# A change to a kernel

A Trainium2 kernel in raw Bass. Each change is traced through the code before it is run; then its result is given, and at the end why.

## The inputs

From the reference program:

~~~python
D_MODEL = 1024
BATCH = 1
SEQ = 256
DEPTH = 1
DEC_BATCH = 8
DEC_SEQ = 8
PAST_LEN = 1024
PAGE_SIZE = 128
GLA_HEADS = 4
GLA_DK = D_MODEL // 2 // GLA_HEADS
GLA_DV = D_MODEL // GLA_HEADS
GLA_LOWRANK = 16
GLA_GATE_NORM = 16.0
GLA_CHUNK = 16
MOBA_HEADS = 8
MOBA_HD = 64
MOBA_BLOCK = 256
MOBA_TOPK = 3
MOBA_QCHUNK = 16
ROPE_THETA = 10000.0
N_EXPERTS = 32
TOP_K = 4
D_FF = D_MODEL
SWIGLU_LIMIT = 7.0
SWIGLU_ALPHA = 1.702
MOE_BLOCK = 128
EPS = 1e-6
GLA_KW = GLA_HEADS * GLA_DK
GLA_VW = GLA_HEADS * GLA_DV
MOBA_W = MOBA_HEADS * MOBA_HD
IN_SPLITS = (GLA_KW, GLA_KW, GLA_VW, GLA_VW, GLA_LOWRANK, MOBA_W, MOBA_W, MOBA_W, D_MODEL, D_MODEL)
IN_WIDTH = 2 * GLA_KW + 2 * GLA_VW + GLA_LOWRANK + 3 * MOBA_W + 2 * D_MODEL
kernel_name = 'hybrid_gla_moba_moe_decode_step'
_drawn_inputs = setup_inputs
def setup_inputs(seed: int = 0) -> dict:
    key = jax.random.key(seed)
    ks = jax.random.split(key, 32)
    n_pages = PAST_LEN // PAGE_SIZE
    n_used = DEC_BATCH * n_pages
    n_pool = n_used + (n_used + 3) // 4
    def nrm(k, shape, scale):
        return jax.random.normal(k, shape, jnp.float32) * scale
    D = D_MODEL
    return {
        'x_prompt': nrm(ks[0], (BATCH, SEQ, D), 1.0),
        'x_sample': nrm(ks[1], (DEC_BATCH, DEC_SEQ, D), 1.0),
        'cache_k': nrm(ks[2], (DEPTH, n_pool, PAGE_SIZE, MOBA_HEADS, MOBA_HD), 1.0),
        'cache_v': nrm(ks[3], (DEPTH, n_pool, PAGE_SIZE, MOBA_HEADS, MOBA_HD), 1.0),
        'state_gla': nrm(ks[4], (DEPTH, DEC_BATCH, GLA_HEADS, GLA_DK, GLA_DV), 1.0),
        'page_table': jax.random.permutation(ks[5], n_pool)[:n_used].reshape(DEC_BATCH, n_pages).astype(jnp.int32),
        'c_prompt': nrm(ks[6], (BATCH, D), 1.0),
        'c_sample': nrm(ks[7], (DEC_BATCH, D), 1.0),
        'w_ada': nrm(ks[8], (DEPTH, D, 6 * D), D ** -0.5),
        'b_ada': nrm(ks[9], (DEPTH, 6 * D), 0.01),
        'g_norm1': 1.0 + nrm(ks[10], (DEPTH, D), 0.02),
        'w_in': nrm(ks[11], (DEPTH, D, IN_WIDTH), D ** -0.5),
        'w_gla_a2': nrm(ks[12], (DEPTH, GLA_LOWRANK, GLA_KW), GLA_LOWRANK ** -0.5),
        'b_gla_a2': nrm(ks[13], (DEPTH, GLA_KW), 0.1),
        'g_gla_head': 1.0 + nrm(ks[14], (DEPTH, GLA_DV), 0.02),
        'w_proj_gla': nrm(ks[15], (DEPTH, GLA_VW, D), GLA_VW ** -0.5),
        'w_proj_moba': nrm(ks[16], (DEPTH, MOBA_W, D), MOBA_W ** -0.5),
        'w_out': nrm(ks[17], (DEPTH, D, D), D ** -0.5),
        'g_norm2': 1.0 + nrm(ks[18], (DEPTH, D), 0.02),
        'w_router': nrm(ks[19], (DEPTH, D, N_EXPERTS), D ** -0.5),
        'b_router': nrm(ks[20], (DEPTH, N_EXPERTS), 0.01),
        'w_gate_up': nrm(ks[21], (DEPTH, N_EXPERTS, D, 2 * D_FF), D ** -0.5),
        'b_gate_up': nrm(ks[22], (DEPTH, N_EXPERTS, 2 * D_FF), 0.01),
        'w_down': nrm(ks[23], (DEPTH, N_EXPERTS, D_FF, D), D_FF ** -0.5),
        'b_down': nrm(ks[24], (DEPTH, N_EXPERTS, D), 0.01),
        'g_final': 1.0 + nrm(ks[25], (D,), 0.02),
    }
def setup_inputs(seed=0):
    import zlib
    import numpy as np
    out = dict(_drawn_inputs(seed))
    spreads = {}
    factors = {'g_norm1': 2.721,
     'g_gla_head': 3.607,
     'b_gate_up': 38.225,
     'b_down': 55.177,
     'g_final': 7.639,
     'g_norm2': 3.526,
     'b_router': 6.247}
    for name, (base, spread) in spreads.items():
        noise = np.random.default_rng([zlib.crc32(name.encode()), seed]).standard_normal(out[name].shape)
        drawn = base * np.exp(spread * noise) if base else spread * noise
        out[name] = __import__('jax').numpy.asarray(drawn.astype(out[name].dtype))
    for name, factor in factors.items():
        out[name] = (out[name] * factor).astype(out[name].dtype)
    return out
~~~

## The kernel

This version passes the check below. Parts that the changes do not touch are left out, as marked.

~~~python
from contextlib import ExitStack
import concourse.bass as bass
from concourse import mybir
F32 = mybir.dt.float32
I32 = mybir.dt.int32
U32 = mybir.dt.uint32
ACT = mybir.ActivationFunctionType
ALU = mybir.AluOpType
AX = mybir.AxisListType.X
P = 128
D = 1024
KD = D // P
# ... lines 13 to 15 left out
TILES = ((0, 128), (128, 128), (256, 64))
# ... lines 17 to 29 left out
NE, TOPK = 32, 4
BT = 64
# ... lines 32 to 37 left out
SLOT = 4096
RING = 6
PRE = 4
# ... lines 41 to 88 left out
class Steps:
    def __init__(self, engine, sem):
        self.engine, self.sem, self.fixed, self.local, self.loop, self.per = engine, sem, 0, 0, None, 0
    def link(self, ins):
        ins.then_inc(self.sem, 1)
        self.local += 1
        done = self.fixed + self.local
        self.engine.wait_ge(self.sem, done if self.loop is None else self.loop * self.per + done)
# ... lines 97 to 101 left out
def decoder_layer(nc, x_prompt, x_sample, cache_k, cache_v, state_gla, page_table, c_prompt, c_sample,
                  w_ada, b_ada, g_norm1, w_in, w_gla_a2, b_gla_a2, g_gla_head, w_proj_gla, w_proj_moba,
                  w_out, g_norm2, w_router, b_router, w_gate_up, b_gate_up, w_down, b_down, g_final, consts,
                  y_prompt, y_sample, k_prompt, v_prompt, gla_prompt, k_sample, v_sample, gla_sample):
    with ExitStack() as ctx:
        def sb(name, shape, dt=F32):
            return ctx.enter_context(nc.sbuf_tensor(name, shape, dt))
        def sem(name):
            return ctx.enter_context(nc.semaphore(name))
        ring = sb("ring", [P, RING, SLOT])
        mem = sb("mem", [P, NMEM])
        late = ring[:, PRE:RING, :].rearrange("p a b -> p (a b)")
# ... lines 114 to 210 left out
        r0 = o + 5120
        lg = part(mem, r0, 3, NE)
        top = part(mem, r0 + 96, 3, 8)
        topf = part(mem, r0 + 120, 3, 8)
        oh = part(mem, r0 + 144, 3, TOPK, NE)
        pick = part(mem, r0 + 528, 3, NE)
        pos = part(mem, r0 + 624, 3, NE)
        cnt = part(mem, r0 + 720, NE)
        xtra = part(mem, r0 + 752, NE)
        xend = part(mem, r0 + 784, NE)
        nblk = part(mem, r0 + 816, 3, NE)
        col = part(mem, r0 + 912, 3, NE)
        lg_f = part(mem, r0 + 1772, T)
        rtmp = part(mem, m0 + 9216, 3, TOPK, NE)
        row_k = part(mem, m0 + 9600, 3 * TOPK)
        col_k = part(mem, m0 + 9612, 3 * TOPK)
        row_oh = part(mem, m0 + 5120, 3 * TOPK, BT)
        pair_oh = part(mem, m0 + 6656, 2, 3 * TOPK, NCOL)
        slot_oh, col_oh = pair_oh[:, 0], pair_oh[:, 1]
        slot1 = part(mem, m0 + 7904, 3, NCOL)
        sel = part(mem, m0 + 8060, NCOL)
        sel_e = part(mem, m0 + 8112, 2)
        hot = [part(mem, r0 + 2152, 3, BT), part(mem, r0 + 2344, 3, BT)]
        g_all = part(mem, m0 + 11776, 3, P)
        rtmp2 = part(mem, m0 + 10240, 3 * TOPK, NCOL)
        gates = part(mem, r0 + 1148, 3, TOPK)
        gsum = part(mem, r0 + 1160, 3)
        xcmp = part(mem, r0 + 1164, NX, NE)
        gate_p = part(mem, o + 2560, D)
        gate_s = part(mem, o + 3584, D)
        gate_x = part(mem, m0 + 8704, KD, NS_TOK)
        gfin = part(mem, g0 + 6144, D)
        gate_sl = part(mem, r0 + 2100, NCOL)
        spread = [part(mem, o, T), part(mem, o + T, T)]
        y_gated = part(mem, o + 2 * T, D)
        tok_row = const("scan")
        ssq = part(mem, r0 + 2092, 3)
        rinv = part(mem, r0 + 2095, 3)
        topi = sb("topi", [P, 3, 8], U32)
        tok_f = sb("tok_f", [P, NCOL])
        eid = sb("eid", [P, NX + 1], I32)
        ptab = sb("ptab", [P, NB * NPAGES], I32)
        ps = ctx.enter_context(nc.psum_tensor("ps", [P, 8, 512], F32))
        land = [sem(f"land{i}") for i in range(RING)]
        slot_used = sem("slot_used")
        s0_used = sem("s0_used")
        cst_in, vec_in, c_in, x_in_s, wsm_in, pt_in = (sem(n) for n in ("cst_in", "vec_in", "c_in", "x_land", "wsm_in", "pt_in"))
        dve_step, act_step, eps_sb = sem("dve_step"), sem("act_step"), sem("eps_sb")
        vecT_ps, vecT_sb, c_exp, c_silu, cT_ps, cT_sb = (sem(n) for n in ("vecT_ps", "vecT_sb", "c_exp", "c_silu", "cT_ps", "cT_sb"))
        xT_ps, xT_sb, sq_sb, ss_ps = (sem(n) for n in ("xT_ps", "xT_sb", "sq_sb", "ss_ps"))
        ada_ps, mod_rows, modT_ps, mod_done = (sem(n) for n in ("ada_ps", "mod_rows", "modT_ps", "mod_done"))
        hp_sb, h_done, hs_done, rms_sb = sem("hp_sb"), sem("h_done"), sem("hs_done"), sem("rms_sb")
        fm_ps, fm_sb, gr_sb, tm_ps, tm_sb = (sem(n) for n in ("fm_ps", "fm_sb", "gr_sb", "tm_ps", "tm_sb"))
        gla_d, gla_a, q128_sb = sem("gla_d"), sem("gla_a"), sem("q128_sb")
        kt_ps, kt_sb, km_sb, qm_sb, att_ps, att_sb, d_ps, s_new, o_part = (
            sem(n) for n in ("kt_ps", "kt_sb", "km_sb", "qm_sb", "att_ps", "att_sb", "d_ps", "s_new", "o_part"))
        o_sq, o_norm, ot_ps, ot_sb = (sem(n) for n in ("o_sq", "o_norm", "ot_ps", "ot_sb"))
        ms_ps, ms_max, ms_exp, mt_ps, mt_sb, mo_ps, mo_sb, mot_ps, mot_sb = (
            sem(n) for n in ("ms_ps", "ms_max", "ms_exp", "mt_ps", "mt_sb", "mo_ps", "mo_sb", "mot_ps", "mot_sb"))
        q_sb, kt2_ps, kt2_sb, cs_ps, cs_max, cs_exp, cp_ps, cp_a, cp_d, co_ps, co_sb, cot_ps, cot_sb = (
            sem(n) for n in ("q_sb", "kt2_ps", "kt2_sb", "cs_ps", "cs_max", "cs_exp", "cp_ps", "cp_a", "cp_d",
                             "co_ps", "co_sb", "cot_ps", "cot_sb"))
        pj_ps, pj_sb, sq2_sb, ss2_ps, rt_ps, h2t_ps, h2t_sb = (
            sem(n) for n in ("pj_ps", "pj_sb", "sq2_sb", "ss2_ps", "rt_ps", "h2t_ps", "h2t_sb"))
        lgf_ps, lgf_sb, picked, rank_ps, hot_sb, pair_sb, slots_ps, g_max, g_exp, route_done = (
            sem(n) for n in ("lgf_ps", "lgf_sb", "picked", "rank_ps", "hot_sb", "pair_sb", "slots_ps", "g_max", "g_exp",
                             "route_done"))
        v_land = [sem("v_land0"), sem("v_land1")]
        bias_in = sem("bias_in")
        xg_ps, xg_sb, xe_ps, xe_sb, glu_sb, sig_sb, act_sb, at_ps, at_sb, y_sb = (
            sem(n) for n in ("xg_ps", "xg_sb", "xe_ps", "xe_sb", "glu_sb", "sig_sb", "act_sb", "at_ps", "at_sb", "y_sb"))
        dve_moe, zero_sb, gfin_in, gate_x_sb, gall_ps, slots_sb = (
            sem(n) for n in ("dve_moe", "zero_sb", "gfin_in", "gate_x_sb", "gall_ps", "slots_sb"))
        spread_sb, comb_ps, gated_sb, sum_sb, last_ps, last_sb = (
            sem(n) for n in ("spread_sb", "comb_ps", "gated_sb", "sum_sb", "last_ps", "last_sb"))
        x3_sb, rms3_sb, rinv_sb, out_sb = ([sem(f"{w}{t}") for t in range(3)] for w in ("x3_sb", "rms3_sb", "rinv_sb", "out_sb"))
        turns = sem("turns")
        k_out, v_out, gs_out, y_stored = (sem(n) for n in ("k_out", "v_out", "gs_out", "y_stored"))
        N_ADA = [[0, 1, 2, 3], [7, 9, 11, 13], [15, 17, 19, 20]]
        N_GQ, N_GK, N_TM, N_GR = 4, 5, (6, 8, 10, 12, 14), (16, 18)
        N_S0, N_BA, N_CACHE, N_PROJ = 21, 23, 27, 43
        N_PRE = 48
        w_in2 = w_in[0]
        w2d = {N_GQ: (w_in2, C_GQ), N_GK: (w_in2, C_GK)}
        for c, c0 in enumerate((C_GV, C_GV + 512, C_MQ, C_MK, C_MV)):
            w2d[N_TM[c]] = (w_in2, c0)
        for c in range(2):
            w2d[N_GR[c]], w2d[N_BA + c], w2d[N_BA + 2 + c] = (w_in2, C_GR + 512 * c), (w_in2, C_BA + 512 * c), (w_in2, C_BB + 512 * c)
        for n, w, c0 in ((N_PROJ, w_proj_gla, 0), (N_PROJ + 1, w_proj_gla, 512), (N_PROJ + 3, w_out, 0), (N_PROJ + 4, w_out, 512)):
            w2d[n] = (w[0], c0)
        ada_of = {N_ADA[g][q]: (g, q) for g in range(3) for q in range(4)}
        landed, total = {}, [0] * PRE
        for n in range(N_PRE):
# ... lines 304 to 306 left out
            total[n % PRE] += 16 * (NPAGES if pages else 1)
            landed[n] = total[n % PRE]
        land0 = total + [0, 0]
# ... lines 310 to 324 left out
        def item(n):
            return ring[:, n % PRE, :].rearrange("p (a b) -> p a b", b=512)
        def wait_item(eng, n):
            eng.wait_ge(land[n % PRE], landed[n])
# ... lines 329 to 332 left out
        def _(sp):
# ... lines 334 to 345 left out
            def load(n):
                if n >= PRE:
                    sp.wait_ge(*used[n - PRE])
                if n in w2d:
                    w, c0 = w2d[n]
                    sp.dma_start(item(n), w[:, c0:c0 + 512].rearrange("(k p) n -> p k n", p=P)).then_inc(land[n % PRE], 16)
                elif n in ada_of:
                    g, q = ada_of[n]
                    sp.dma_start(ring[:, n % PRE, :].rearrange("p (k n) -> p k n", k=2),
                                 w_ada[0, 2 * P * q:2 * P * (q + 1), 2048 * g:2048 * (g + 1)].rearrange("(k p) n -> p k n", p=P)).then_inc(land[n % PRE], 16)
                elif n in (N_S0, N_S0 + 1):
                    b = 4 * (n - N_S0)
                    sp.dma_start(ring[:, n % PRE, :].rearrange("p (b n) -> p b n", n=DV),
                                 state_gla[0, b:b + 4].rearrange("b h k v -> k (b h) v")).then_inc(land[n % PRE], 16)
                else:
                    sp.dma_start(ring[:, n % PRE, :].rearrange("p (k n) -> p k n", n=D),
                                 w_proj_moba[0].rearrange("(k p) n -> p k n", p=P)).then_inc(land[n % PRE], 16)
            for n in range(N_S0 - 1):
                load(n)
            sp.wait_ge(tm_sb, 12)
            sp.dma_start(k_prompt[0, 0].rearrange("(a p) h d -> p a (h d)", p=P), rot[:, 1, 0:2, :]).then_inc(k_out, 16)
            sp.dma_start(k_sample[0].rearrange("b l h d -> (b l) (h d)"), rot[0:64, 1, 2, :]).then_inc(k_out, 16)
            load(N_S0 - 1)
            sp.wait_ge(tm_sb, 15)
            sp.dma_start(v_prompt[0, 0].rearrange("(a p) h d -> p a (h d)", p=P), mv_tok[:, 0:2, :]).then_inc(v_out, 16)
            sp.dma_start(v_sample[0].rearrange("b l h d -> (b l) (h d)"), mv_tok[0:64, 2, :]).then_inc(v_out, 16)
            for n in range(N_S0, N_S0 + PRE):
                load(n)
            sp.wait_ge(s_new, 2 * GH)
            sp.dma_start(gla_prompt[0, 0].rearrange("h k v -> k h v"), state).then_inc(gs_out, 16)
            for half in range(2):
                sp.wait_ge(s_new, 2 * GH + 8 * GH)
                n = N_S0 + half
                sp.dma_start(gla_sample[0, 4 * half:4 * half + 4].rearrange("b h k v -> k (b h) v"),
                             ring[:, n % PRE, :].rearrange("p (b n) -> p b n", n=DV)).then_inc(s0_used, 16)
                sp.wait_ge(s0_used, 16 * (half + 1))
            for n in range(N_S0 + PRE, N_CACHE):
                load(n)
            sp.wait_ge(pt_in, 16)
            def key_pages(b, par):
                n = N_CACHE + 2 * par
                for j in range(NPAGES):
                    page = sp.value_load(ptab[0:1, bass.ds(b * NPAGES + j, 1)], min_val=0, max_val=cache_k.shape[1] - 1)
                    sp.dma_start(item(n)[:, j, :], k_pages[bass.ds(page, 1)].rearrange("o s n -> s (o n)")).then_inc(land[n % PRE], 16)
            for b in range(2):
                sp.wait_ge(*used[N_CACHE + 2 * b - PRE])
                key_pages(b, b)
            with sp.Fori(1, NB // 2) as i:
                for par in range(2):
                    b = i * 2 + par
                    sp.wait_ge(kt2_ps, b * 8 - 8)
                    sp.sem_inc(turns, 1)
# ... lines 398 to 411 stand in the diff
            sp.wait_ge(cot_sb, NB + 1)
            sp.dma_start(gfin, g_final.rearrange("(o d) -> o d", o=1).to_broadcast([P, D])).then_inc(gfin_in, 16)
            sp.wait_ge(pj_sb, 24)
            for half in range(2):
                sp.dma_start(b_gu[32 * half:32 * half + 32, :], b_gate_up[0, :, 1024 * half:1024 * half + 1024]).then_inc(bias_in, 16)
            sp.wait_ge(zero_sb, 1)
            for half in range(2):
                sp.dma_start(y_out[1][64 * half:64 * half + NE, :], b_down[0, :, 512 * half:512 * half + 512]).then_inc(bias_in, 16)
            sp.wait_ge(hs_done, 2)
            sp.wait_ge(h_done, 2 * KD)
# ... lines 422 to 430 stand in the diff
                    e = i * 2 + par
                    expert_loads(e)
            sp.wait_ge(route_done, 1)
            n_extra = sp.value_load(eid[0:1, NX:NX + 1], min_val=0, max_val=NX)
            with sp.If(n_extra > 0):
# ... lines 436 to 442 stand in the diff
            for t in (0, 1, 2):
                t0, n = TILES[t]
                sp.wait_ge(out_sb[t], 1)
                out = y_prompt[0, t0:t0 + n, :] if t < 2 else y_sample.rearrange("b l d -> (b l) d")
                sp.dma_start(out, x_res[0:n, t, :]).then_inc(y_stored, 16)
            sp.wait_ge(gfin_in, 16)
            sp.wait_ge(y_stored, 48)
            sp.wait_ge(k_out, 32)
            sp.wait_ge(v_out, 32)
            sp.wait_ge(gs_out, 16)
            sp.wait_ge(s0_used, 32)
        @block.tensor
        def _(pe):
            mm = nc.tensor.matmul
            def tr(out, in_, n=P):
                return nc.tensor.transpose(out, in_, ident[0:n, 0:n])
            pe.wait_ge(cst_in, 16)
            pe.wait_ge(vec_in, 80)
            tr(ps[:, 0, 0:NVEC], vraw[0:NVEC, :], NVEC).then_inc(vecT_ps, 1)
            pe.wait_ge(x_in_s, 32)
            for k in range(KD):
                if k >= 3:
                    pe.wait_ge(xT_sb, k - 2)
                for t, (t0, n) in enumerate(TILES):
                    last = tr(ps[:, 2 + k % 3, t0:t0 + n], x_tok[0:n, t, k * P:(k + 1) * P], n)
                last.then_inc(xT_ps, 1)
            pe.wait_ge(c_silu, 1)
            for k in range(KD):
                last = tr(ps[:, 1, 16 * k:16 * k + 9], craw[0:9, k * P:(k + 1) * P], 9)
            last.then_inc(cT_ps, 1)
            pe.wait_ge(sq_sb, 8)
            for k in range(KD):
                last = mm(ps[:, 5, 0:T], ones, sq[:, k, :], start=k == 0, stop=k == KD - 1)
            last.then_inc(ss_ps, 1)
            def ada(g, q):
                if q == 0 and g:
                    pe.wait_ge(mod_done, g)
                elif q == 0:
                    pe.wait_ge(cT_sb, 1)
                wait_item(pe, N_ADA[g][q])
                w = ring[:, N_ADA[g][q] % PRE, :].rearrange("p (k n) -> p k n", k=2)
# ... lines 484 to 545 left out
            for j in range(8):
                which, p = divmod(j, 4)
# ... lines 548 to 560 left out
            def att_scores(u):
                t, h = divmod(u, GH)
# ... lines 563 to 568 left out
            def o_and_delta(u):
                t, h = divmod(u, GH)
# ... lines 571 to 606 left out
            def sample_out(h):
# ... lines 608 to 614 left out
                for a in range(2):
                    for j in range(4):
                        c = 2 * j + a
                        prior = ring[:, (N_S0 + c // 4) % PRE, ((c % 4) * GH + h) * DV:((c % 4) * GH + h + 1) * DV]
                        last = mm(ps[32 * j:32 * j + 32, 5 + u % 2, 0:DV], qm[:, h % 2, c, :], prior, start=False, stop=a == 1)
                last.then_inc(o_part, 1)
            def sample_deltas(h):
                pe.wait_ge(km_sb, h + 1)
                for i, c in enumerate(DELTAS):
                    rows = slice(32 * (c // 4), 32 * (c // 4) + 32)
# ... lines 625 to 627 left out
                    mm(ps[:, (8 * h + i) % 3, 0:DV], km[rows, h % 2, c % 4, :], v_tok[rows, 2, h * DV:(h + 1) * DV],
# ... lines 629 to 689 left out
            def cache_keys(b, half, par):
                nk = N_CACHE + 2 * par
                pe.wait_ge(land[nk % PRE], half * (16 * NPAGES) + landed[nk])
                for jj in range(2 * PAIRS):
                    p, f = divmod(jj, 2)
# ... lines 695 to 735 left out
            def project(n):
                which, m = divmod(n, KD)
# ... lines 738 to 744 left out
                w = ring[:, it % PRE, :].rearrange("p (k n) -> p k n", k=kc)
# ... lines 746 to 788 left out
                    pe.wait_ge(h_done, KD + 4 * a + j + 1)
                    last = mm(ps[32 * j:32 * j + 32, 5, 0:T], w_rt[:, 4 * a + j, :], hT[:, 4 * a + j, :], start=a == 0, stop=a == 1)
            last.then_inc(lgf_ps, 1)
            pe.wait_ge(lgf_sb, 1)
            for t, (t0, n) in enumerate(TILES):
                last = mm(ps[0:n, 6, NE * t:NE * t + NE], lg_f[:, t0:t0 + n], const("stack"), start=True, stop=True)
            last.then_inc(rt_ps, 1)
            for t, (t0, n) in enumerate(TILES):
                for f in range(2):
                    if 2 * t + f >= 4:
                        pe.wait_ge(h2t_sb, 2 * t + f - 3)
                    for q in range(4):
                        last = tr(ps[0:n, (2 * t + f) % 4, q * P:(q + 1) * P], hT[:, 4 * f + q, t0:t0 + n])
                    last.then_inc(h2t_ps, 1)
            pe.wait_ge(picked, 1)
            mm(ps[:, 4, 0:NE], const("before"), pick[:, 0, :], start=True, stop=True)
            for tt in range(3):
                nn, cols = TILES[tt][1], slice(NE * (tt + 1), 4 * NE)
                mm(ps[:, 4, cols], ones[0:nn, :], pick[0:nn, tt, None, :].to_broadcast([nn, 3 - tt, NE]), start=tt == 0, stop=False)
            for t in (2, 1):
                n = TILES[t][1]
                last = mm(ps[0:n, 4, NE * t:NE * t + NE], const("before")[0:n, 0:n], pick[0:n, t, :], start=False, stop=t == 1)
            last.then_inc(rank_ps, 1)
            def gather(par, n):
                pe.wait_ge(hot_sb, n + 1)
                for t, (_, rows) in enumerate(TILES):
                    for f in range(2):
                        last = mm(ps[64 * f:64 * f + 64, 0, :], hot[par][0:rows, t, :], h2_tok[0:rows, t, 512 * f:512 * f + 512],
                                  start=t == 0, stop=t == 2)
                last.then_inc(xg_ps, 1)
            def tokens_t(n):
                pe.wait_ge(xg_sb, n + 1)
                for j in range(4):
                    c0 = 2 * P * (j // 2) + j % 2
                    last = tr(ps[:, 1, j * P:(j + 1) * P], x_in[:, c0:c0 + 2 * P - 1:2])
                last.then_inc(xe_ps, 1)
            def gate_up_bias(par):
                for q in range(4):
                    rows = slice(32 * (q // 2), 32 * (q // 2) + 32)
                    mm(ps[64 * (q % 2):64 * (q % 2) + 64, 2 + q // 2, :], sel_e[rows, par:par + 1].to_broadcast([32, BT]),
                       b_gu[rows, 512 * (q % 2):512 * (q % 2) + 512], start=True, stop=False)
# ... lines 830 to 842 stand in the diff
                    last = tr(ps[:, 1, c * P:(c + 1) * P], act_m[:, c:c + 4 * P - 3:4])
                last.then_inc(at_ps, 1)
# ... lines 845 to 857 stand in the diff
                    rows = slice(64 * f, 64 * f + 64)
                    last = mm(ps[0:n, bank + f, :], spread[par][rows, t0:t0 + n], y_out[par][rows, :], start=True, stop=True)
                last.then_inc(done, 1)
            def expert(par, n):
                pe.wait_ge(y_sb, n)
                gather(1 - par, n + 1)
                pe.wait_ge(spread_sb, n)
# ... lines 865 to 877 stand in the diff
            gate_up_bias(0)
            tokens_t(0)
            gate_up(0, 16)
            gather(1, 1)
            pe.wait_ge(pair_sb, 1)
            for j in range(3 * TOPK):
                nn = TILES[j // TOPK][1]
                last = mm(ps[0:BT, 7, 0:2 * NCOL], row_oh[0:nn, j, :], pair_oh[0:nn, :, j, :], start=j == 0, stop=j == 3 * TOPK - 1)
            last.then_inc(slots_ps, 1)
            for t, (t0, n) in enumerate(TILES):
                last = tr(ps[:, 6, t0:t0 + n], g_all[0:n, t, :], n)
            last.then_inc(gall_ps, 1)
            pe.wait_ge(gate_x_sb, 1)
            for i in range(10):
                if i > 1:
                    pe.wait_ge(h2t_sb, i + 5)
                for q in range(4):
                    m, bank, cols = 4 * (i % 2) + q, 4 + i % 2, slice(q * P, (q + 1) * P)
                    if i < 2:
                        last = mm(ps[:, bank, cols], modT[:, 5, m, 0:1].to_broadcast([P, P]), ident, start=True, stop=True)
                    elif i < 4:
                        last = mm(ps[0:NS_TOK, bank, cols], gate_x[:, m, :], ident, start=True, stop=True)
                    else:
                        t0, n = TILES[(i - 4) // 2]
                        last = tr(ps[0:n, bank, cols], xT[:, m, t0:t0 + n])
                last.then_inc(h2t_ps, 1)
            pe.wait_ge(slots_sb, 1)
            combine(1, 0, 6, comb_ps)
            pe.wait_ge(h2t_sb, 16)
            combine(1, 1, 4, comb_ps)
            down(0, 16, 2)
            tokens_t(1)
# ... lines 910 to 916 stand in the diff
                expert(1, i * 2 + 3)
            expert(0, NE - 2)
            n = NE - 1
            pe.wait_ge(y_sb, n)
            pe.wait_ge(spread_sb, n)
# ... lines 922 to 928 stand in the diff
            n_extra = pe.value_load(eid[0:1, NX:NX + 1], min_val=0, max_val=NX)
            with pe.If(n_extra > 0):
                with pe.Fori(0, NX) as i:
                    with pe.If(i < n_extra):
                        n = i + NE
                        pe.wait_ge(y_sb, n)
# ... lines 935 to 942 stand in the diff
                        combine(0, 0, 4, comb_ps)
                        combine(0, 1, 6, comb_ps)
                        pe.wait_ge(gated_sb, n * 3 + 1)
                        pe.sem_inc(turns, 1)
                        combine(0, 2, 4, comb_ps)
                        pe.wait_ge(gated_sb, n * 3 + 3)
                    pe.nop()
            pe.wait_ge(y_sb, NE)
            pe.wait_ge(spread_sb, NE)
            pe.wait_ge(gated_sb, 3 * NE)
            for t in range(3):
                combine(1, t, (4, 6, 2)[t], last_ps)
        @block.scalar
        def _(act):
            a = nc.scalar
            act.wait_ge(c_in, 32)
            a.activation(cexp[0:9, :], craw[0:9, :], ACT.Exp, scale=-1.0).then_inc(c_exp, 1)
            for k in range(KD):
                act.wait_ge(xT_ps, k + 1)
                a.copy(xT[:, k, :], ps[:, 2 + k % 3, 0:T]).then_inc(xT_sb, 1)
            act.wait_ge(vecT_sb, 1)
            act.wait_ge(eps_sb, 1)
            act.wait_ge(ss_ps, 1)
            a.activation(rstd, ps[:, 5, 0:T], ACT.Sqrt, scale=1.0 / D, bias=eps).then_inc(rms_sb, 1)
            def shifted(shift, before):
                for k in range(KD):
                    act.wait_ge(hp_sb, before + k + 1)
                    a.activation(hT[:, k, 0:NP_TOK], hT[:, k, 0:NP_TOK], ACT.Identity, bias=modT[:, shift, k, 0:1]).then_inc(h_done, 1)
            shifted(0, 0)
            for n in range(13):
                act.wait_ge(fm_ps, n + 1)
                bank = ps[:, n % 3, 0:T]
                if n == 0:
                    a.copy(gaT[0:16, :], bank[0:16, :]).then_inc(fm_sb, 1)
                elif n < 5:
                    a.copy(gqT[:, n - 1, :], bank).then_inc(fm_sb, 1)
                elif n < 9:
                    a.copy(gkT[:, n - 5, :], bank).then_inc(fm_sb, 1)
                else:
                    h = n - 9
                    a.activation(elT[:, h, :], bank, ACT.Identity, bias=vT[:, V_BA2 + h:V_BA2 + h + 1]).then_inc(fm_sb, 1)
# ... lines 984 to 997 left out
            for n in range(21, 29):
                act.wait_ge(fm_ps, n + 1)
                which, p = divmod(n - 21, 4)
# ... lines 1001 to 1063 left out
            for j in range(6):
                t, f = divmod(j, 2)
# ... lines 1066 to 1118 left out
            for t in range(3):
                n = TILES[t][1]
                act.wait_ge(x3_sb[t], 1)
                a.activation(ring[0:n, 3 + t, 0:D], x_res[0:n, t, :], ACT.Square, accum_out=ssq[0:n, t:t + 1]).then_inc(rms3_sb[t], 1)
# ... lines 1123 to 1125 left out
        def _(dve):
# ... lines 1127 to 1231 left out
            for n in range(15):
                c, t = divmod(n, 3)
                rows = TILES[t][1]
                dve.wait_ge(tm_ps, n + 1)
                bank = ps[0:rows, 3 + t, :]
                if t == 2:
                    to = v_tok[0:rows, 2, 512 * c:512 * c + 512] if c < 2 else raw[0:rows, :] if c < 4 else mv_tok[0:rows, 2, :]
                    for f in range(2):
                        last = v.tensor_copy(to[:, 256 * f:256 * f + 256], ps[64 * f:64 * f + 64, 5, 0:256])
                    if c in (2, 3):
                        link(last)
                        bank = raw[0:rows, :]
                    else:
                        last.then_inc(tm_sb, 1)
                elif c < 2:
                    v.tensor_copy(v_tok[0:rows, t, 512 * c:512 * c + 512], bank).then_inc(tm_sb, 1)
                elif c == 4:
                    v.tensor_copy(mv_tok[0:rows, t, :], bank).then_inc(tm_sb, 1)
                if 2 <= c < 4:
                    x = bank.rearrange("p (h a d) -> p h a d", a=2, d=HD // 2)
                    r = rot[0:rows, c - 2, t, :].rearrange("p (h a d) -> p h a d", a=2, d=HD // 2)
                    cos = const("cos")[0:rows, None, 32 * t:32 * t + 32].to_broadcast([rows, MH, 32])
                    sin = const("sin")[0:rows, None, 32 * t:32 * t + 32].to_broadcast([rows, MH, 32])
                    s = tmp[0:rows, 0:256].rearrange("p (h d) -> p h d", d=32)
# ... lines 1256 to 1280 left out
            def new_state(u):
                t, h = divmod(u, GH)
# ... lines 1283 to 1288 left out
            def normed(u):
                t, h = divmod(u, GH)
# ... lines 1291 to 1345 left out
            for h in range(GH):
                u = 2 * GH + h
                for i, c in enumerate(DELTAS):
# ... lines 1349 to 1356 left out
                    s0 = ring[:, (N_S0 + c // 4) % PRE, ((c % 4) * GH + h) * DV:((c % 4) * GH + h + 1) * DV]
# ... lines 1358 to 1383 left out
            def queries(b):
                for hh in range(2):
                    rows = slice(64 * hh, 64 * hh + 64)
                    last = v.tensor_copy(qs[rows, :, 8 * hh:8 * hh + 8], mqT[rows, :, bass.ds(b * LS + NP_TOK, LS)])
                last.then_inc(q_sb, 1)
            def cache_max(b):
# ... lines 1390 to 1394 left out
                link(v.tensor_tensor(tmp[:, 0:NS_TOK], ps[:, 6, 0:NS_TOK], const("own")[:, bass.ds(b * NS_TOK, NS_TOK)], ALU.add))
# ... lines 1396 to 1420 left out
            def cache_out(b):
                dve.wait_ge(cot_ps, b + 1)
                for hh in range(2):
                    rows = slice(64 * hh, 64 * hh + 64)
                    src = ps[rows, 7, 0:P].rearrange("p (a r) -> p a r", r=32)[:, :, 8 * hh:8 * hh + 8]
                    last = v.tensor_copy(oTm[rows, :, bass.ds(b * LS + NP_TOK, LS)], src)
                last.then_inc(cot_sb, 1)
            def projected(n):
                which, m = divmod(n, KD)
# ... lines 1430 to 1494 left out
            def token_slots(par, n):
                for t, (_, rows) in enumerate(TILES):
                    v.tensor_scalar(hot[par][0:rows, t, :], const("iota")[0:rows, :], 1.0, slot1[0:rows, t, bass.ds(n, 1)], ALU.add, ALU.is_equal)
                v.tensor_copy(sel_e[:, par:par + 1], sel[:, bass.ds(n, 1)]).then_inc(hot_sb, 1)
# ... lines 1499 to 1514 left out
            v.scalar_tensor_tensor(pos, nblk, float(-BT), pos, ALU.mult, ALU.add)
            link(v.tensor_tensor(cnt, const("iota")[:, 0:NE], xtra, ALU.subtract))
            link(v.tensor_tensor(col, col, cnt[:, None, :].to_broadcast([P, 3, NE]), ALU.mult))
            v.tensor_tensor(rtmp, oh, pos[:, :, None, :].to_broadcast([P, 3, TOPK, NE]), ALU.mult)
            link(v.tensor_tensor(col, col, nblk, ALU.add))
            v.tensor_reduce(row_k.rearrange("p (t k) -> p t k", k=TOPK), rtmp, AX, ALU.add)
            link(v.tensor_tensor(col, col, xtra[:, None, :].to_broadcast([P, 3, NE]), ALU.add))
            link(v.tensor_tensor(rtmp, oh, col[:, :, None, :].to_broadcast([P, 3, TOPK, NE]), ALU.mult))
            v.tensor_tensor(row_oh, row_k[:, :, None].to_broadcast([P, 3 * TOPK, BT]), const("iota")[:, None, :].to_broadcast([P, 3 * TOPK, BT]), ALU.is_equal)
            link(v.tensor_reduce(col_k.rearrange("p (t k) -> p t k", k=TOPK), rtmp, AX, ALU.add))
            link(v.tensor_tensor(col_oh, col_k[:, :, None].to_broadcast([P, 3 * TOPK, NCOL]),
                                 const("iota")[:, None, 0:NCOL].to_broadcast([P, 3 * TOPK, NCOL]), ALU.is_equal))
            v.tensor_tensor(slot_oh, col_oh, const("tokno")[:, :, None].to_broadcast([P, 3 * TOPK, NCOL]), ALU.mult)
            link(v.scalar_tensor_tensor(rtmp2, row_k[:, :, None].to_broadcast([P, 3 * TOPK, NCOL]), 1.0, col_oh, ALU.add, ALU.mult))
            link(v.tensor_reduce(slot1[:, :, NE:NCOL], rtmp2[:, :, NE:NCOL].rearrange("p (t k) c -> p t c k", k=TOPK), AX, ALU.add))
            dve.wait_ge(g_exp, 1)
            for t, (t0, n) in enumerate(TILES):
                last = v.reciprocal(gsum[0:n, t:t + 1], gsum[0:n, t:t + 1])
            link(last)
            for t, (t0, n) in enumerate(TILES):
                last = v.tensor_scalar(gates[0:n, t, :], gates[0:n, t, :], gsum[0:n, t:t + 1], None, ALU.mult)
            link(last)
            for t0, t1, n in ((0, 2, P), (2, 3, NS_TOK)):
                js = slice(TOPK * t0, TOPK * t1)
                g = gates[0:n, t0:t1, :].rearrange("p t k -> p (t k)")[:, :, None]
                v.tensor_tensor(col_oh[0:n, js, :], col_oh[0:n, js, :], g.to_broadcast([n, TOPK * (t1 - t0), NCOL]), ALU.mult)
                last = v.tensor_tensor(rtmp[0:n, t0:t1].rearrange("p t k e -> p (t k) e"), oh[0:n, t0:t1].rearrange("p t k e -> p (t k) e"),
                                       g.to_broadcast([n, TOPK * (t1 - t0), NE]), ALU.mult)
            link(last)
            for t, (_, n) in enumerate(TILES):
                last = v.tensor_reduce(g_all[0:n, t, 0:NE], rtmp[0:n, t].rearrange("p k e -> p e k"), AX, ALU.add)
            link(last)
            v.tensor_copy(g_all[:, :, 64:64 + NE], g_all[:, :, 0:NE]).then_inc(pair_sb, 1)
            link(v.tensor_tensor(xcmp, xend[:, None, :].to_broadcast([P, NX, NE]),
                                 const("iota")[:, 0:NX, None].to_broadcast([P, NX, NE]), ALU.is_le))
            link(v.tensor_reduce(cnt[:, 0:NX], xcmp, AX, ALU.add))
            link(v.tensor_scalar(cnt[:, 0:NX], cnt[:, 0:NX], float(NE - 1), None, ALU.min))
            v.tensor_scalar(sel[:, NE:NE + NX], cnt[:, 0:NX], const("erow"), None, ALU.is_equal)
            link(v.tensor_copy(cnt[0:1, NX:NX + 1], xend[0:1, NE - 1:NE]))
            v.tensor_copy(eid[0:1, :], cnt[0:1, 0:NX + 1]).then_inc(route_done, 1)
            for b in range(T // 64):
# ... lines 1556 to 1562 stand in the diff
                dve.wait_ge(glu_sb, n + 1)
                v.scalar_tensor_tensor(lin, lin, 1.0, glu, ALU.add, ALU.mult).then_inc(dve_moe, 1)
                dve.wait_ge(dve_moe, n * 2 + 2)
# ... lines 1566 to 1572 stand in the diff
                n = TILES[t][1]
                g = (gate_s if t == 2 else gate_p)[0:n, :]
                return (v.tensor_tensor(y_gated[0:n, :].rearrange("p (f d) -> p f d", f=2), ps[0:n, bank:bank + 2, :],
                                        g.rearrange("p (f d) -> p f d", f=2), ALU.mult),
                        lambda: v.tensor_tensor(x_res[0:n, t, :], x_res[0:n, t, :], y_gated[0:n, :], ALU.add))
            def add_rows(t, bank, tiles):
                dve.wait_ge(comb_ps, tiles + 1)
                dve.wait_ge(sum_sb, tiles)
                first, second = summed(t, bank)
                first.then_inc(gated_sb, 1)
                dve.wait_ge(gated_sb, tiles + 1)
                second().then_inc(sum_sb, 1)
            token_slots(1, 1)
            activated(0)
            dve.wait_ge(slots_ps, 1)
            for half in range(2):
                rows = slice(BT * half, BT * half + BT)
                v.tensor_scalar(tok_f[rows, :], ps[0:BT, 7, 0:NCOL], float(FREE), None, ALU.add)
                v.tensor_copy(gate_sl[rows, :], ps[0:BT, 7, NCOL:2 * NCOL])
            dve.wait_ge(gall_ps, 1)
            dve.wait_ge(h2t_sb, 16)
            v.tensor_copy(spread[1], ps[:, 6, 0:T]).then_inc(slots_sb, 1)
            dve.wait_ge(slots_sb, 1)
            add_rows(0, 6, 0)
            add_rows(1, 4, 1)
            expert_rows(0, 0)
            add_rows(2, 6, 2)
            token_slots(0, 2)
            activated(1)
            add_rows(0, 4, 3)
            add_rows(1, 6, 4)
            dve.wait_ge(comb_ps, 3)
            expert_rows(1, 1)
            add_rows(2, 4, 5)
            with dve.Fori(0, NE // 2 - 1) as i:
                for par in range(2):
                    n = i * 2 + (2 + par)
                    token_slots(1 - par, n + 1)
                    activated(n)
                    add_rows(0, 6 - 2 * par, n * 3)
                    add_rows(1, 4 + 2 * par, n * 3 + 1)
# ... lines 1614 to 1649 left out
        def _(pool):
            g = nc.gpsimd
            pool.wait_ge(pt_in, 16)
            def value_pages(b, par):
                n = N_CACHE + 2 * par + 1
                for j in range(NPAGES):
                    page = pool.value_load(ptab[0:1, bass.ds(b * NPAGES + j, 1)], min_val=0, max_val=cache_k.shape[1] - 1)
                    pool.dma_start(item(n)[:, j, :], v_pages[bass.ds(page, 1)].rearrange("o s n -> s (o n)")).then_inc(v_land[par], 16)
            for b in range(2):
                pool.wait_ge(*used[N_CACHE + 2 * b + 1 - PRE])
# ... lines 1660 to 1668 left out
_INS = ['x_prompt', 'x_sample', 'cache_k', 'cache_v', 'state_gla', 'page_table', 'c_prompt', 'c_sample',
        'w_ada', 'b_ada', 'g_norm1', 'w_in', 'w_gla_a2', 'b_gla_a2', 'g_gla_head', 'w_proj_gla', 'w_proj_moba',
        'w_out', 'g_norm2', 'w_router', 'b_router', 'w_gate_up', 'b_gate_up', 'w_down', 'b_down', 'g_final']
# ... lines 1672 to 1685 left out
~~~

## The check

Each version is built for the chip and then run in the instruction-level simulator with its race detector on. The run must end, and the outputs must be finite and agree with the reference within bounds. A version can fail by a data race, a semaphore race, a deadlock, NaN or inf, wrong values, a read of memory that it has not written, or a refusal by the build. The simulator fills memory that was never written with NaN and refuses most reads of bytes that still belong to an earlier tile. The race detector takes semaphore waits and drains, with what follows from them, as order. Queue order serves between TensorE's matmuls and transposes, except in the row-tile case below; on another engine it does not order a compute instruction's write after an earlier compute instruction's read, whatever the distance. It also counts as data races, when nothing orders them, two engines on one PSUM bank and 32-partition quadrant, reads included; two matmuls from different row tiles of one tiling mode into one bank and quadrant; and two Pool instructions in which different Q7 cores both read or both write the same 16 partitions, the cores being counted from each operand's start partition. A wait on an engine's compute instruction covers its earlier compute instructions. Most reads of SBUF or PSUM bytes last written under another tensor's name are refused, padding included.

## Change 1, to the kernel above

~~~diff
--- before.py
+++ after.py
@@ -398,14 +398,16 @@
                     key_pages(b, par)
             for n in range(N_PROJ, N_PRE):
                 load(n)
+            def expert_half(e, h):
+                s, k = divmod(h, 2)
+                if s < PRE:
+                    rows = w_gate_up[0, bass.ds(e, 1), 2 * P * s:2 * P * (s + 1), :].rearrange("o (p k) n -> p (o k n)", p=P)
+                else:
+                    rows = w_down[0, bass.ds(e, 1), 4 * P * (s - PRE):4 * P * (s - PRE + 1), :].rearrange("o (p k) n -> p (o k n)", p=P)
+                sp.dma_start(ring[:, s, 2048 * k:2048 * k + 2048], rows[:, 2048 * k:2048 * k + 2048]).then_inc(land[s], 16)
             def expert_slot(e, s):
-                if s < PRE:
-                    sp.dma_start(ring[:, s, :],
-                                 w_gate_up[0, bass.ds(e, 1), 2 * P * s:2 * P * (s + 1), :].rearrange("o (p k) n -> p (o k n)", p=P)).then_inc(land[s], 16)
-                else:
-                    k = s - PRE
-                    sp.dma_start(ring[:, s, :],
-                                 w_down[0, bass.ds(e, 1), 4 * P * k:4 * P * (k + 1), :].rearrange("o (p k) n -> p (o k n)", p=P)).then_inc(land[s], 16)
+                expert_half(e, 2 * s)
+                expert_half(e, 2 * s + 1)
             for s in range(PRE):
                 sp.wait_ge(*used[N_PRE - PRE + s])
                 expert_slot(0, s)
@@ -422,9 +424,9 @@
             expert_slot(0, PRE)
             expert_slot(0, PRE + 1)
             def expert_loads(e):
-                for s in range(RING):
-                    sp.wait_ge(slot_used, e * RING + (s + 1 - RING))
-                    expert_slot(e, s)
+                for h in range(2 * RING):
+                    sp.wait_ge(slot_used, e * (2 * RING) + (h + 1 - 2 * RING))
+                    expert_half(e, h)
             expert_loads(1)
             with sp.Fori(1, NE // 2) as i:
                 for par in range(2):
@@ -436,7 +438,7 @@
                 with sp.Fori(0, NX) as i:
                     with sp.If(i < n_extra):
                         e = sp.value_load(eid[0:1, bass.ds(i, 1)], min_val=0, max_val=NE - 1)
-                        sp.wait_ge(slot_used, (i + NE) * RING)
+                        sp.wait_ge(slot_used, (i + NE) * (2 * RING))
                         for s in range(RING):
                             expert_slot(e, s)
                     sp.nop()
@@ -830,13 +832,13 @@
             def gate_up(n, weights):
                 pe.wait_ge(xe_sb, n + 1)
                 for s in range(PRE):
-                    pe.wait_ge(land[s], weights + land0[s])
                     w = ring[:, s, :].rearrange("p (k n) -> p k n", k=2)
                     for k in range(2):
+                        pe.wait_ge(land[s], weights + (land0[s] + 16 * k))
                         for q in range(4):
                             out = ps[64 * (q % 2):64 * (q % 2) + 64, 2 + q // 2, :]
                             last = mm(out, xeT[:, 2 * (s % 2) + k, s // 2, :], w[:, k, 512 * q:512 * q + 512], start=False, stop=s == 3 and k == 1)
-                    last.then_inc(slot_used, 1)
+                        last.then_inc(slot_used, 1)
             def down(n, weights, copied):
                 pe.wait_ge(act_sb, n + 1)
                 for c in range(4):
@@ -845,13 +847,15 @@
                 pe.wait_ge(xg_sb, copied)
                 pe.wait_ge(at_sb, n + 1)
                 for s in range(2):
-                    pe.wait_ge(land[PRE + s], weights)
                     w = ring[:, PRE + s, :].rearrange("p (k n) -> p k n", k=4)
                     for k in range(4):
+                        if k % 2 == 0:
+                            pe.wait_ge(land[PRE + s], weights + 8 * k)
                         for f in range(2):
                             last = mm(ps[64 * f:64 * f + 64, 0, :], actT[:, k, s, :], w[:, k, 512 * f:512 * f + 512],
                                       start=s == 0 and k == 0, stop=s == 1 and k == 3)
-                    last.then_inc(slot_used, 1)
+                        if k % 2:
+                            last.then_inc(slot_used, 1)
             def combine(par, t, bank, done):
                 t0, n = TILES[t]
                 for f in range(2):
@@ -865,13 +869,13 @@
                 for t in range(2):
                     pe.wait_ge(gated_sb, n * 3 + (t - 1))
                     combine(1 - par, t, 4 + 2 * ((1 - par + t) % 2), comb_ps)
-                down(n, (n + 1) * 16, n + 2)
+                down(n, n * 32 + 16, n + 2)
                 tokens_t(n + 1)
                 pe.wait_ge(gated_sb, n * 3 + 1)
                 pe.sem_inc(turns, 1)
                 combine(1 - par, 2, 4 + 2 * ((3 - par) % 2), comb_ps)
                 gate_up_bias(1 - par)
-                gate_up(n + 1, (n + 2) * 16)
+                gate_up(n + 1, n * 32 + 48)
             pe.wait_ge(bias_in, 64)
             pe.wait_ge(h2t_sb, 6)
             gather(0, 0)
@@ -910,7 +914,7 @@
             pe.wait_ge(gated_sb, 1)
             combine(1, 2, 6, comb_ps)
             gate_up_bias(1)
-            gate_up(1, 32)
+            gate_up(1, 48)
             expert(1, 1)
             with pe.Fori(0, NE // 2 - 2) as i:
                 expert(0, i * 2 + 2)
@@ -922,7 +926,7 @@
             for t in range(2):
                 pe.wait_ge(gated_sb, 3 * n + t - 1)
                 combine(0, t, 4 + 2 * t, comb_ps)
-            down(n, (n + 1) * 16, n + 1)
+            down(n, n * 32 + 16, n + 1)
             pe.wait_ge(gated_sb, 3 * n + 1)
             combine(0, 2, 4, comb_ps)
             pe.wait_ge(route_done, 1)
@@ -935,8 +939,8 @@
                         gather(0, n)
                         gate_up_bias(0)
                         tokens_t(n)
-                        gate_up(n, (n + 1) * 16)
-                        down(n, (n + 1) * 16, n + 1)
+                        gate_up(n, n * 32 + 16)
+                        down(n, n * 32 + 16, n + 1)
                         pe.wait_ge(y_sb, n + 1)
                         pe.wait_ge(spread_sb, n + 1)
                         pe.wait_ge(gated_sb, n * 3)
@@ -1556,7 +1560,7 @@
                 last = v.tensor_scalar(tok_row[:, 64 * b:64 * b + 64], const("iota"), 64.0 * b, None, ALU.add)
             link(last)
             def activated(n):
-                dve.wait_ge(slot_used, n * RING + PRE)
+                dve.wait_ge(slot_used, n * (2 * RING) + 2 * PRE)
                 v.tensor_scalar(glu, ps[:, 2, :], LIMIT, None, ALU.min).then_inc(glu_sb, 1)
                 v.tensor_scalar(lin, ps[:, 3, :], LIMIT, -LIMIT, ALU.min, ALU.max).then_inc(dve_moe, 1)
                 dve.wait_ge(dve_moe, n * 2 + 1)
@@ -1566,7 +1570,7 @@
                 dve.wait_ge(sig_sb, n + 1)
                 v.tensor_tensor(act_m, lin, sig, ALU.mult).then_inc(act_sb, 1)
             def expert_rows(par, n):
-                dve.wait_ge(slot_used, n * RING + RING)
+                dve.wait_ge(slot_used, n * (2 * RING) + 2 * RING)
                 v.tensor_copy(y_out[par], ps[:, 0, :]).then_inc(y_sb, 1)
                 v.tensor_scalar(spread[par], tok_row, tok_f[:, bass.ds(n, 1)], gate_sl[:, bass.ds(n, 1)], ALU.is_equal, ALU.mult).then_inc(spread_sb, 1)
             def summed(t, bank):
~~~

### Trace

1. The diff in order.
 - SP: `expert_half(e, h)` writes half a slot, `ring[:, s, 2048*k:2048*k+2048]`, adding 16 to `land[s]`. `expert_slot` now issues both halves.
 - SP: `expert_loads` runs 12 halves, waiting on `slot_used` in units of 12 per expert. The extra-block loop waits for `(i + NE) * 12`.
 - PE: `gate_up` waits on `land[s]` per k and increments `slot_used` per k. It uses PSUM banks 2 and 3.
 - PE: `down` waits at k = 0 and 2 and increments at k = 1 and 3. Its matmuls use bank 0.
 - PE: the `weights` arguments in `expert`, the prologue, the tail and the extra blocks change.
 - DVE: `activated` waits for `12n + 8` and `expert_rows` for `12n + 12`.

2. Halves and layout. For s < 4, `rows` has 2 rows of 2048 per partition, flattened as (o k n). Half 0 is k = 0, columns 0..2047, and half 1 is k = 1. `gate_up` views the slot with `k=2`, so `w[:, 0]` is exactly half 0. For s = 4 or 5, `rows` has 4 rows of 1024; half 0 holds k = 0, 1 and half 1 holds k = 2, 3. `down` waits at k = 0 and again at k = 2, which matches. `divmod(h, 2)` gives s = 0..5 for h = 0..11, so there is no index outside RING = 6. Source and destination are both 128 by 2048 fp32, and the slot's bytes are the same as before under the name `ring`.

3. Do the `slot_used` counts agree? `gate_up` gives 4 * 2 = 8 increments and `down` gives 2 * 2 = 4, so 12 per expert. PE order is gate_up(0), down(0), gate_up(1), down(1), and so on.
 - After gate_up(n) the count is 12n + 8, the value in `activated`. After down(n) it is 12n + 12, the value in `expert_rows`.
 - Load e = 1, h = 0 waits for 12 + 1 - 12 = 1, the use of expert 0's half 0. Its h = 11 waits for 12, the last half of down(0).
 - Load e = 16, h = 5 waits for 192 + 6 - 12 = 186 = 12*15 + 6. That is the sixth half consumed by gate_up(15), slot 2 k = 1.
 - Load e = 31, h = 11 waits for 372, the end of down(30).
 - Extra block i = 0 waits for 384 = 32 * 12.
 All agree, so each overwrite follows the read of the same half.

4. Do the totals in `land` agree? Each expert adds 32 to each of six semaphores.
 - gate_up(0, 16): k = 0 wants land0 + 16, k = 1 wants land0 + 32.
 - gate_up(1, 48): 48 and 64, which is 32*1 + 16 and 32*1 + 32.
 - expert(1, 1) calls gate_up(2, 80): 80 and 96. A middle call, n = 15, gives gate_up(16, 528): 528 and 544.
 - down(0, 16, 2), an unchanged line, waits for 16 at k = 0 and 16 + 8*2 = 32 at k = 2. down(31) waits for 1008 and 1024 = 32 * 32.
 - Extra block n = 32: 1040 and 1056.
 `land0` for slots 4 and 5 is 0, so `down` need not add it. Every threshold is reachable, and no deadlock comes from the arithmetic.

5. Does a loop cycle of waits arise? SP issues halves in the order PE consumes them. Half h of expert e needs only uses of expert e - 1, and PE needs only loads already permitted. For e = 1, h = 0 is permitted after the first k step of gate_up(0), which in turn needs only expert 0's loads. No cycle shows.

6. Which increment meets the intermediate threshold? Expert 0, slot 0: `expert_slot(0, 0)` calls `expert_half(0, 0)` and then `expert_half(0, 1)`, with nothing between them. Both are SP DMAs ending in `.then_inc(land[s], 16)` on the same `land[0]`. Before them `land[0]` stands at land0[0]. PE then runs `pe.wait_ge(land[s], weights + (land0[s] + 16 * k))` with weights = 16 and k = 0, so it asks for land0 + 16 while up to 32 increments are outstanding. The first matmuls read `w[:, 0, ...]`, which is half 0. The question is whether land0 + 16 implies that half 0 has landed.

7. Queue order is the only candidate. The Trainium skill's DMA page states that completion is not FIFO per issuing engine, and that two DMAs in flight sharing one semaphore let a later DMA's early engine completions fill the count of an earlier one. Each DMA here has 128 partitions, so 16 engines post one increment each. Thirteen from half 0 and three from half 1 make 16, or all sixteen from half 1. Taken as one increment of 16, either DMA could still meet the wait. Nothing printed orders half 1's increment after the PE wait.

8. Does the per-half `slot_used` wait close this later on? For e = 1, slot 0: half 0 is issued at `slot_used` 1 and half 1 at `slot_used` 2. The second depends on PE having used expert 0's half 1, not on expert 1's half 0 having landed. PE reaches 2 in gate_up(0) and its wait for land0 + 48 comes only in gate_up(1), so both DMAs are outstanding together ahead of the wait. The same holds for e = 16: thresholds 181 and 182, both passed in gate_up(15), before the wait for land0 + 528. In `down`, thresholds 12e - 3 and 12e - 2 are both passed in down(e - 1), with the wait at 32e + 16 afterwards. The ambiguity therefore exists in every expert and every slot, extra blocks included.

9. How did the previous form avoid it? It had one 16 per slot per expert, and the next load of that slot waited on a `slot_used` that PE raised after waiting for the earlier landing. So no second increment could be outstanding when a value was awaited. Other multi-DMA semaphores whose waits are printed, such as `bias_in` 64, `y_stored` 48 and `k_out` 32, are waited on at the full total. `s0_used` is awaited at 16 before the second DMA is issued. None of them has the new shape.

10. Remaining places. PSUM banks are unchanged, and the start and stop flags stay on the same matmuls. Moving `last.then_inc` inside the k loop attaches it to a real matmul. DVE still reads banks 2 and 3 after the eighth increment. The DMA operands keep one dtype and partition dim 0. Any use of `slot_used` or `land` in the left-out scalar and pool lines cannot be judged.

11. Forecast. The thresholds, layout and reuse waits are consistent. The fault is the half-way wait on `land[s]` with two DMAs in flight on that semaphore, first met for slot 0 of expert 0 at land0 + 16. A wait that either DMA's increment can meet is a semaphore race, and it does not depend on values or routing. The unordered read of half 0 follows from it, but the ambiguous wait is the root and should be the first report.

Verdict before the run: it fails with a semaphore race (chance of passing: 7 in 100).

### Result

The version failed with a semaphore race.

~~~text
SemaphoreRace: PE (I-3085) waits for semaphore $104 land4 >= 16, which can be met by SP (I-729) (incremented it to 16) and also by SP (I-730) (incremented it to 32): on hardware the wait may pass after either.
~~~

## Trying a fix

Steps 6 and 7 found this fault; the message shows it at `land4`, in `down(0, 16, 2)`, instead of slot 0: SP's I-729 and I-730 are the two halves of `expert_slot(0, PRE)`. Each half needs its own semaphore, in all six slots, with counts of 16 per expert.

~~~diff
--- before.py
+++ after.py
@@ -253,4 +253,5 @@
         ps = ctx.enter_context(nc.psum_tensor("ps", [P, 8, 512], F32))
         land = [sem(f"land{i}") for i in range(RING)]
+        land_hi = [sem(f"land_hi{i}") for i in range(RING)]
         slot_used = sem("slot_used")
         s0_used = sem("s0_used")
@@ -405,5 +406,5 @@
                 else:
                     rows = w_down[0, bass.ds(e, 1), 4 * P * (s - PRE):4 * P * (s - PRE + 1), :].rearrange("o (p k) n -> p (o k n)", p=P)
-                sp.dma_start(ring[:, s, 2048 * k:2048 * k + 2048], rows[:, 2048 * k:2048 * k + 2048]).then_inc(land[s], 16)
+                sp.dma_start(ring[:, s, 2048 * k:2048 * k + 2048], rows[:, 2048 * k:2048 * k + 2048]).then_inc((land, land_hi)[k][s], 16)
             def expert_slot(e, s):
                 expert_half(e, 2 * s)
@@ -835,5 +836,5 @@
                     w = ring[:, s, :].rearrange("p (k n) -> p k n", k=2)
                     for k in range(2):
-                        pe.wait_ge(land[s], weights + (land0[s] + 16 * k))
+                        pe.wait_ge((land, land_hi)[k][s], weights if k else weights + land0[s])
                         for q in range(4):
                             out = ps[64 * (q % 2):64 * (q % 2) + 64, 2 + q // 2, :]
@@ -851,5 +852,5 @@
                     for k in range(4):
                         if k % 2 == 0:
-                            pe.wait_ge(land[PRE + s], weights + 8 * k)
+                            pe.wait_ge((land, land_hi)[k // 2][PRE + s], weights)
                         for f in range(2):
                             last = mm(ps[64 * f:64 * f + 64, 0, :], actT[:, k, s, :], w[:, k, 512 * f:512 * f + 512],
@@ -870,5 +871,5 @@
                     pe.wait_ge(gated_sb, n * 3 + (t - 1))
                     combine(1 - par, t, 4 + 2 * ((1 - par + t) % 2), comb_ps)
-                down(n, n * 32 + 16, n + 2)
+                down(n, (n + 1) * 16, n + 2)
                 tokens_t(n + 1)
                 pe.wait_ge(gated_sb, n * 3 + 1)
@@ -876,5 +877,5 @@
                 combine(1 - par, 2, 4 + 2 * ((3 - par) % 2), comb_ps)
                 gate_up_bias(1 - par)
-                gate_up(n + 1, n * 32 + 48)
+                gate_up(n + 1, (n + 2) * 16)
             pe.wait_ge(bias_in, 64)
             pe.wait_ge(h2t_sb, 6)
@@ -915,5 +916,5 @@
             combine(1, 2, 6, comb_ps)
             gate_up_bias(1)
-            gate_up(1, 48)
+            gate_up(1, 32)
             expert(1, 1)
             with pe.Fori(0, NE // 2 - 2) as i:
@@ -927,5 +928,5 @@
                 pe.wait_ge(gated_sb, 3 * n + t - 1)
                 combine(0, t, 4 + 2 * t, comb_ps)
-            down(n, n * 32 + 16, n + 1)
+            down(n, (n + 1) * 16, n + 1)
             pe.wait_ge(gated_sb, 3 * n + 1)
             combine(0, 2, 4, comb_ps)
@@ -940,6 +941,6 @@
                         gate_up_bias(0)
                         tokens_t(n)
-                        gate_up(n, n * 32 + 16)
-                        down(n, n * 32 + 16, n + 1)
+                        gate_up(n, (n + 1) * 16)
+                        down(n, (n + 1) * 16, n + 1)
                         pe.wait_ge(y_sb, n + 1)
                         pe.wait_ge(spread_sb, n + 1)
~~~

Each semaphore now has one expert DMA outstanding: the next on it follows a `slot_used` count that PE raises after its wait for the previous one. Expert n needs 16 * (n + 1), plus `land0[s]` only for first halves, because `land_hi` starts at zero. Six more semaphores must fit beside the printed ones, within the 256 on the core, of which some are reserved. A left-out use of `land`, or a fault hidden behind this one, remains a risk; the printed counts agree, so a pass is likely. Chance of passing: 88 in 100.

The patched version passed the check.

The pass confirms that one semaphore per half, with thresholds of 16 per expert, leaves no wait that either half can meet; no chip ran the patched version. The patch cures the fault in all six slots and keeps half-slot loading and release, for six more semaphores. "Each half needs its own semaphore" is too strong: waiting for a slot's full total would also close the race, but would give up starting on the first half.

## Why change 1 failed

The Trainium skill's DMA page gives the deciding rule: DMA completion is not FIFO per issuing engine, so of two DMAs in flight on one semaphore, the later one's engine completions can fill the earlier one's count.

Before the change there was one DMA per slot, and the next load of that slot followed a `slot_used` that PE raised after its wait.

A chip would be harmed too: PE could multiply with bytes of half 0 that have not landed (not run).

The trace in hindsight. Steps 6 to 8 decided it; steps 7 and 8 each contain one claim that goes too far, named below.

Step 11 is false in "first met for slot 0 of expert 0 at land0 + 16": the message reports `land4 >= 16`, the k = 0 wait of `down(0, 16, 2)`. By the Trainium skill's DMA page a completion increment lands only after every earlier write from its engine. `pe.wait_ge(bias_in, 64)` stands before `gate_up(0, 16)`, and SP issues the four `bias_in` DMAs, each of 32 rows and so over all 16 engines, after both halves of slots 0 to 3 of expert 0. Those halves have therefore landed before PE waits for them, and step 8's "every expert and every slot" is false for them; it holds for slots 4 and 5 of expert 0 and for the later experts. This fits the report at `land4`, though the message does not show how the detector passed over slots 0 to 3.

By the same rule step 7's "or all sixteen from half 1" is no danger: on each engine half 1's increment lands after half 0's writes, so all sixteen would mean that half 0 had landed. A mix such as thirteen and three is the danger.

The other numbers recount correctly: 12 `slot_used` per expert, 186 for e = 16 and h = 5, thresholds 181 and 182, and 1008 and 1024 for the last `down`. The patched version keeps the same layout and `slot_used` counts, which supports steps 2, 3 and 5; it replaces the `land` thresholds of step 4.

To carry over. When one DMA is split into parts that are consumed separately, check every wait below the full total: if both parts can be in flight on one semaphore, the lower value does not say which part landed.
